# A change to a kernel

A Trainium2 kernel in Tile. Each change is traced through the code before it is run; then its result is given, and at the end why.

## The inputs

From the reference program:

~~~python
D_MODEL = 1024
BATCH = 1
SEQ = 256
DEPTH = 1
N_META = 16
D_MIX = D_MODEL
D_SC = D_MIX // 2
D_CF = D_MIX - D_SC
N_GROUPS_SC = 8
N_GROUPS_CF = 8
SC_WIDTH = 3
CF_WIDTH = 31
D_IN = 3 * D_SC + 2 * D_CF
PEER_HEADS = 8
PEER_N_KEYS = 128
PEER_N_EXPERTS = PEER_N_KEYS * PEER_N_KEYS
PEER_D_KEY = 256
PEER_D_HALF = PEER_D_KEY // 2
PEER_TOPK = 16
PEER_CHUNK = 256
EPS = 1e-6
CHUNK = 64
QBLK = 128
SB_HEADS = 8
SB_HEAD_DIM = D_MODEL // SB_HEADS
DF_HEADS = 8
DF_HEAD_DIM = D_MODEL // (2 * DF_HEADS)
SB_W = SB_HEADS * SB_HEAD_DIM
DF_QK_W = DF_HEADS * 2 * DF_HEAD_DIM
DF_V_W = DF_HEADS * 2 * DF_HEAD_DIM
IN_W = 3 * SB_W + 2 * DF_QK_W + DF_V_W
D_FF = -(-(8 * D_MODEL) // (3 * 256)) * 256
_drawn_inputs = setup_inputs
def setup_inputs(seed=0):
    out = dict(first_inputs(seed))
    for name, value in second_inputs(seed + 1).items():
        if name != "x":
            out[name + "_2"] = value
    return out
def setup_inputs(seed=0):
    import zlib
    import numpy as np
    out = dict(_drawn_inputs(seed))
    spreads = {}
    factors = {'out_norm_g_sc': 2.881,
     'b_gate_2': 2.723,
     'lam_q1_2': 3.552,
     'subln_g_2': 2.677,
     'cf_ln_g': 3.081,
     'cf_ln_b': 2.971,
     'out_norm_g_cf': 3.904,
     'norm_ffn_g': 3.926}
    for name, (base, spread) in spreads.items():
        noise = np.random.default_rng([zlib.crc32(name.encode()), seed]).standard_normal(out[name].shape)
        drawn = base * np.exp(spread * noise) if base else spread * noise
        out[name] = __import__('jax').numpy.asarray(drawn.astype(out[name].dtype))
    for name, factor in factors.items():
        out[name] = (out[name] * factor).astype(out[name].dtype)
    return out
~~~

## The kernel

This version passes the check below.

~~~python
from contextlib import ExitStack
import concourse.bass as bass
import concourse.tile as tile
from concourse import mybir
from concourse.masks import make_identity
from concourse._compat import with_exitstack
F32 = mybir.dt.float32
F32R = mybir.dt.float32r
I32 = mybir.dt.int32
U32 = mybir.dt.uint32
AF = mybir.ActivationFunctionType
ALU = mybir.AluOpType
AX = mybir.AxisListType
PSUM = bass.MemoryType.PSUM
DRAM = bass.MemoryType.DRAM
P = 128
D = 1024
NM = 16
T = 256
L = NM + T
KC = D // P
NH = 8
NK = 128
TOPK = 16
CW = 31
SCW = 3
NFF = 22
EPS = 1e-6
BIG = 1.0e30
NEG_MAX = -3.4028234663852886e38
AHEAD = 400
XN = 1
_VECS = [
    ("norm_mix_g", 8), ("norm_mix_g_2", 8), ("b_gate_2", 16),
    ("sc_conv_w", 12), ("cf_conv_w", 124), ("cf_conv_b", 4), ("cf_ln_g", 4), ("cf_ln_b", 4),
    ("out_norm_g_sc", 4), ("out_norm_g_cf", 4), ("subln_g_2", 1),
]
_OFF, _n = {}, 0
for _name, _w in _VECS:
    _OFF[_name] = _n
    _n += _w
NV = _n
@with_exitstack
def two_blocks(ctx, tc, x, feats, vecs, w_in, w_out, w_q, keys, u, v, final_g, meta2, w_in2, lams, w_gate,
               w_br_sb, w_br_df, w_out2, w_fg, w_fu, w_fd, final_g2, gains, out):
    nc = tc.nc
    const = ctx.enter_context(tc.tile_pool(name="const", bufs=1))
    wraw = ctx.enter_context(tc.tile_pool(name="wraw", bufs=5))
    whi = ctx.enter_context(tc.tile_pool(name="whi", bufs=3))
    wlo = ctx.enter_context(tc.tile_pool(name="wlo", bufs=3))
    dram = ctx.enter_context(tc.tile_pool(name="dram", bufs=1, space=DRAM))
    pacc = ctx.enter_context(tc.tile_pool(name="pacc", bufs=1, space=PSUM))
    pmm = ctx.enter_context(tc.tile_pool(name="pmm", bufs=4, space=PSUM))
    def phase(name):
        st = ExitStack()
        pool = st.enter_context(tc.tile_pool(name=name, bufs=1, reuse_waits="tile"))
        return st, pool
    def mm_tile(name):
        return pmm.tile([P, 512], F32, tag="mm", name=name)
    turn = [0]
    def at_tile(name):
        turn[0] += 1
        return pacc.tile([P, 512], F32, tag=f"a{turn[0] % 4}", name=name)
    def acc_tiles(name):
        return [pacc.tile([P, 512], F32, tag=f"a{i}", name=f"{name}{i}") for i in range(4)]
    def rows(ap, i):
        return ap[i * P:(i + 1) * P, :]
    units = []
    for c in range(4):
        units += [rows(w_in, 16 + c), rows(w_in, 12 + c)]
    for c in range(4):
        units += [rows(w_in, 8 + c), rows(w_in, c), rows(w_in, 4 + c)]
    units += [rows(w_out, c) for c in range(8)]
    ROUTE = 10
    nu = 0
    for hd in range(NH):
        units += [rows(w_q, 2 * hd), rows(w_q, 2 * hd + 1)]
        units += [rows(u, nu + j) for j in range(ROUTE)]
        nu += ROUTE
    units += [rows(u, i) for i in range(nu, NK)]
    units += [rows(v, i) for i in range(NK)]
    for base in (0, 24):
        for hd in range(NH):
            units += [rows(w_in2, base + hd), rows(w_in2, base + 8 + hd), rows(w_in2, base + 16 + hd)]
    units += [rows(w_gate, m) for m in range(16)]
    units += [rows(w_br_sb, m) for m in range(KC)]
    units += [rows(w_br_df, 0)]
    for m in range(1, KC):
        units += [rows(w_br_df, m), rows(w_out2, m - 1)]
    units += [rows(w_out2, KC - 1)]
    units += [rows(w_fg, 0), rows(w_fu, 0)]
    for m in range(1, NFF):
        units += [rows(w_fg, m), rows(w_fu, m), rows(w_fd, m - 1)]
    units += [rows(w_fd, NFF - 1)]
    loaded, ready, used = [], [], [0]
    held, latest = [], {}
    def queued(after):
        st = ExitStack()
        for i in after:
            st.enter_context(tc.issue_after(i.ins))
        return st
    def load_to(n):
        while len(loaded) < min(n, len(units)):
            i = len(loaded)
            raw = wraw.tile([P, D], F32, tag="raw", name=f"raw{i}")
            nc.sync.dma_start(raw, units[i])
            loaded.append(raw)
    def split_to(n):
        while len(ready) < min(n, len(units)):
            i = len(ready)
            with queued(held):
                hi = whi.tile([P, D], F32R, tag="hi", name=f"hi{i}")
                latest["hi"] = nc.scalar.activation(hi, loaded[i], AF.Copy)
                lo = wlo.tile([P, D], F32R, tag="lo", name=f"lo{i}")
                latest["lo"] = nc.vector.tensor_tensor(lo, loaded[i], hi.bitcast(F32), op=ALU.subtract)
            ready.append((hi, lo))
    def unit(ahead=2):
        n = used[0]
        used[0] += 1
        load_to(n + 5)
        split_to(n + 1 + ahead)
        held.clear()
        return ready[n]
    def mm_w(ps, a, cols):
        hi, lo = unit()
        ahi, alo = a
        for k in range(KC):
            ks = slice(k * P, (k + 1) * P)
            nc.tensor.matmul(ps, hi[:, ks], ahi[:, k, cols], start=(k == 0), stop=False)
            nc.tensor.matmul(ps, hi[:, ks], alo[:, k, cols], start=False, stop=False)
            nc.tensor.matmul(ps, lo[:, ks], ahi[:, k, cols], start=False, stop=(k == KC - 1))
    def mm_a(acc, ahi, alo, first, last):
        hi, lo = unit(1 if last else 2)
        for t in range(2):
            ts = slice(t * P, (t + 1) * P)
            for b in range(2):
                bs = slice(b * 512, (b + 1) * 512)
                ps = acc[2 * t + b]
                nc.tensor.matmul(ps, ahi[:, ts], hi[:, bs], start=first, stop=False)
                nc.tensor.matmul(ps, ahi[:, ts], lo[:, bs], start=False, stop=False)
                nc.tensor.matmul(ps, alo[:, ts], hi[:, bs], start=False, stop=last)
    def col(name, i):
        o = _OFF[name] + i
        return vec[:, o:o + 1]
    def sq_sum(pool, src, n, name, junk):
        ss = pool.tile([P, 2], F32, tag=f"{name}_ss", name=f"{name}_ss")
        for b in range(2):
            bs = slice(b * 512, (b + 1) * 512)
            nc.scalar.activation(junk[:n, bs], src[:n, bs], AF.Square, accum_out=ss[:n, b:b + 1])
        return ss
    def rstd(ss, n):
        nc.vector.tensor_scalar(ss[:n, 0:1], ss[:n, 0:1], 1.0 / D, EPS, op0=ALU.mult, op1=ALU.add)
        latest["root"] = nc.scalar.activation(ss[:n, 1:2], ss[:n, 1:2], AF.Sqrt, bias=ss[:n, 0:1], scale=1.0 / D)
        nc.vector.reciprocal(ss[:n, 1:2], ss[:n, 1:2])
        return ss[:, 1:2]
    def rms_rstd(pool, src, n, name, junk):
        return rstd(sq_sum(pool, src, n, name, junk), n)
    def norm_feat(xn, src, rs, g, n, dst, c0, name):
        ahi, alo = dst
        for half in range(2):
            hs = slice(half * 512, (half + 1) * 512)
            nc.vector.scalar_tensor_tensor(xn[:n, hs], src[:n, hs], rs[:n], g[:n, hs], op0=ALU.mult, op1=ALU.mult)
            ps = mm_tile(f"tr_{name}_{half}")
            for j in range(4):
                c = 4 * half + j
                nc.tensor.transpose(ps[:, j * n:(j + 1) * n], xn[:n, c * P:(c + 1) * P], ident[:n, :n])
            pj = ps[:, :4 * n].rearrange("p (a b) -> p a b", a=4)
            o = (slice(None), slice(4 * half, 4 * half + 4), slice(c0, c0 + n))
            ends = (nc.scalar.activation(ahi[o], pj, AF.Copy),
                    nc.vector.tensor_tensor(alo[o], pj, ahi[o].bitcast(F32), op=ALU.subtract))
        held[:] = ends
    def meta_tile(pool, src, name):
        m = pool.tile([P, KC, NM], F32, tag=f"{name}_m", name=f"{name}_m")
        nc.sync.dma_start(m, src)
        return m
    def meta_feat(pool, m, gname, dst, name):
        sq = pool.tile([P, KC, NM], F32, tag=f"{name}_q", name=f"{name}_q")
        nc.scalar.activation(sq, m, AF.Square)
        ps = at_tile(f"{name}_s")
        for c in range(KC):
            nc.tensor.matmul(ps[:, :NM], ones, sq[:, c, :], start=(c == 0), stop=(c == KC - 1))
        yield
        rs = pool.tile([P, NM], F32, tag=f"{name}_r", name=f"{name}_r")
        nc.scalar.activation(rs, ps[:, :NM], AF.Sqrt, bias=eps, scale=1.0 / D)
        nc.vector.reciprocal(rs, rs)
        o = _OFF[gname]
        g = vec[:, o:o + KC].unsqueeze(2).broadcast_to((P, KC, NM))
        nc.vector.tensor_tensor(m, m, rs.unsqueeze(1).broadcast_to((P, KC, NM)), op=ALU.mult)
        nc.vector.tensor_tensor(m, m, g, op=ALU.mult)
        nc.scalar.activation(dst[0], m, AF.Copy)
        nc.vector.tensor_tensor(dst[1], m, dst[0].bitcast(F32), op=ALU.subtract)
    def first():
        return tc.high_priority(offset=AHEAD)
    def table(func):
        tc.keep_in_program_order(nc.scalar.preload_act_table(func))
    def gain_row(pool, i, tag, queue):
        g = pool.tile([P, D], F32, tag=tag, name=f"gain{i}")
        queue.dma_start(g, gains[i:i + 1, :].broadcast_to((P, D)))
        return g
    ctx.enter_context(tc.manual_schedule(engines={nc.tensor.engine, nc.sync.engine}))
    s_x, px = phase("px")
    s_c, pc = phase("pc")
    nc.scalar.preload_act_table(AF.Sqrt)
    xt = [px.tile([P, D], F32, tag=f"x{t}", name=f"x{t}") for t in range(2)]
    vec = const.tile([P, NV], F32, tag="vec", name="vec")
    nc.sync.dma_start(vec, vecs)
    xf = pc.tile([P, KC, L], F32, tag="xf", name="xf")
    for c in range(0, KC, 2):
        nc.sync.dma_start(xf[:, c:c + 2, :], feats[:, c:c + 2, :])
        if c == 0:
            load_to(1)
    load_to(5)
    ones = const.tile([P, P], F32, tag="ones", name="ones")
    nc.vector.memset(ones, 1.0)
    eps = const.tile([P, 1], F32, tag="eps", name="eps")
    nc.vector.memset(eps, EPS)
    ident = const.tile([P, P], F32, tag="ident", name="ident")
    make_identity(nc, ident)
    xT = (pc.tile([P, KC, L], F32R, tag="xThi", name="xThi"), pc.tile([P, KC, L], F32R, tag="xTlo", name="xTlo"))
    junk = pc.tile([P, D], F32, tag="junk", name="junk")
    sq = pc.tile([P, KC, L], F32, tag="sq", name="sq")
    for c in range(KC):
        g = col("norm_mix_g", c)
        nc.scalar.activation(xT[0][:, c, :], xf[:, c, :], AF.Copy, scale=g)
        nc.vector.scalar_tensor_tensor(xT[1][:, c, :], xf[:, c, :], g, xT[0][:, c, :].bitcast(F32),
                                       op0=ALU.mult, op1=ALU.subtract)
        if c == 1:
            split_to(1)
        if c % 2:
            nc.scalar.activation(sq[:, c - 1:c + 1, :], xf[:, c - 1:c + 1, :], AF.Square)
    for c in range(2, KC, 2):
        nc.gpsimd.tensor_tensor(sq[:, 0:2, :], sq[:, 0:2, :], sq[:, c:c + 2, :], op=ALU.add)
    nc.gpsimd.tensor_tensor(sq[:, 0, :], sq[:, 0, :], sq[:, 1, :], op=ALU.add)
    rs1 = pc.tile([P, L], F32, tag="rs1", name="rs1")
    rs2 = pc.tile([P, L], F32, tag="rs2", name="rs2")
    def x_norm():
        ps = at_tile("x_ss")
        nc.tensor.matmul(ps[:, :L], ones, sq[:, 0, :], start=True, stop=True)
        with first():
            nc.scalar.activation(rs1, ps[:, :L], AF.Sqrt, bias=eps, scale=1.0 / D)
            nc.vector.reciprocal(rs1, rs1)
        nc.gpsimd.tensor_tensor(rs2, rs1, rs1, op=ALU.mult)
    up = pc.tile([P, 4, CW - 1 + L], F32, tag="up", name="up")
    nc.gpsimd.memset(up[:, :, :CW - 1], 0.0)
    cv = pc.tile([P, 4, SCW - 1 + L], F32, tag="cv", name="cv")
    nc.gpsimd.memset(cv[:, :, :SCW - 1], 0.0)
    bg = pc.tile([P, 4, T], F32, tag="bg", name="bg")
    inv = pc.tile([P, P], F32, tag="inv", name="inv")
    nc.gpsimd.memset(inv, 1.0 / 512)
    gd = dram.tile([NK * NK * T, 1], F32, tag="gd", name="gd")
    zero = pc.tile([P, 1024], F32, tag="zero", name="zero")
    nc.gpsimd.memset(zero, 0.0)
    gz = gd.rearrange("(i p f) o -> i p (f o)", p=P, f=1024)
    zleft = list(range(NK * NK * T // (P * 1024)))
    def zero_fill(n):
        for _ in range(min(n, len(zleft))):
            nc.sync.dma_start(gz[zleft.pop()], zero)
    def proj(name, c0=0):
        zero_fill(1 if used[0] > 2 else 0)
        ps = mm_tile(name)
        mm_w(ps[:, :L - c0], xT, slice(c0, L))
        if used[0] == XN:
            x_norm()
        if used[0] == 15:
            for t in range(2):
                nc.sync.dma_start(xt[t], x[t * P:(t + 1) * P, :])
        drip(DRIP)
        if used[0] > 2:
            more_diag(3)
        return ps
    cf = pc.tile([P, 4, T], F32, tag="cf", name="cf")
    PEC = {2: 8, 3: CW}
    DRIP = 4
    diag = {c: pc.tile([P, n, P], F32, tag=f"diag{c}", name=f"diag{c}") for c, n in PEC.items()}
    taps = []
    def conv_vector(c, k):
        src = up[:, c, NM + k:NM + k + T]
        w = col("cf_conv_w", 4 * k + c)
        if k == 0:
            nc.scalar.activation(cf[:, c, :], src, AF.Identity, bias=col("cf_conv_b", c), scale=w)
        else:
            nc.vector.scalar_tensor_tensor(cf[:, c, :], src, w, cf[:, c, :], op0=ALU.mult, op1=ALU.add)
    def drip(n):
        for c, k in taps[:n]:
            conv_vector(c, k)
        del taps[:n]
    dleft = [(c, k) for c in PEC for k in range(PEC[c])]
    def more_diag(n):
        for c, k in dleft[:n]:
            with queued([latest["hi"]]):
                nc.scalar.activation(diag[c][:, k, :], ident, AF.Copy, scale=col("cf_conv_w", 4 * k + c))
        del dleft[:n]
    def conv_tensor(c):
        ps = at_tile(f"conv{c}")
        for k in range(PEC[c]):
            nc.tensor.matmul(ps[:, :T], diag[c][:, k, :], up[:, c, NM + k:NM + k + T], start=(k == 0), stop=(k == PEC[c] - 1))
        nc.scalar.activation(cf[:, c, :], ps[:, :T], AF.Identity, bias=col("cf_conv_b", c))
    for c in range(4):
        pg = proj(f"gg{c}")
        sg = pc.tile([P, L], F32, tag="sg", name=f"sg{c}", bufs=2)
        pa = proj(f"ga{c}")
        nc.vector.tensor_tensor(sg, pg[:, :L], rs1, op=ALU.mult)
        nc.scalar.activation(sg, sg, AF.Sigmoid)
        nc.gpsimd.tensor_tensor(sg, sg, rs1, op=ALU.mult)
        nc.vector.tensor_tensor(up[:, c, CW - 1:], pa[:, :L], sg, op=ALU.mult)
        taps.extend((c, k) for k in range(PEC.get(c, 0), CW))
    ysc = pc.tile([P, 4, T], F32, tag="ysc", name="ysc")
    def short(c):
        pcg = proj(f"cg{c}")
        sc = pc.tile([P, L], F32, tag="sg", name=f"scg{c}", bufs=2)
        nc.vector.tensor_tensor(sc, pcg[:, :L], rs2, op=ALU.mult)
        pxv = proj(f"xv{c}")
        nc.vector.tensor_tensor(cv[:, c, SCW - 1:], pxv[:, :L], sc, op=ALU.mult)
        pbg = proj(f"bg{c}", NM)
        nc.vector.tensor_tensor(bg[:, c, :], pbg[:, :T], rs1[:, NM:], op=ALU.mult)
        nc.vector.tensor_scalar(ysc[:, c, :], cv[:, c, NM:NM + T], col("sc_conv_w", c), None, op0=ALU.mult)
        for k in range(1, SCW):
            nc.vector.scalar_tensor_tensor(ysc[:, c, :], cv[:, c, NM + k:NM + k + T], col("sc_conv_w", 4 * k + c),
                                           ysc[:, c, :], op0=ALU.mult, op1=ALU.add)
        nc.vector.tensor_tensor(ysc[:, c, :], ysc[:, c, :], bg[:, c, :], op=ALU.mult)
    conv_tensor(2)
    short(0)
    short(1)
    short(2)
    conv_tensor(3)
    short(3)
    drip(len(taps))
    m2T = (const.tile([P, KC, NM], F32R, tag="m2hi", name="m2hi"), const.tile([P, KC, NM], F32R, tag="m2lo", name="m2lo"))
    for _ in meta_feat(pc, meta_tile(pc, meta2, "m2"), "norm_mix_g_2", m2T, "m2"):
        pass
    csq = pc.tile([P, 4, T], F32, tag="csq", name="csq")
    def norm_mean():
        mean = at_tile("ln_mean")
        for c in range(4):
            nc.tensor.matmul(mean[:, :T], inv, cf[:, c, :], start=(c == 0), stop=(c == 3))
        for c in range(4):
            nc.vector.tensor_tensor(cf[:, c, :], cf[:, c, :], mean[:, :T], op=ALU.subtract)
            nc.scalar.activation(csq[:, c, :], cf[:, c, :], AF.Square)
    def norm_var():
        var = at_tile("ln_var")
        for c in range(4):
            nc.tensor.matmul(var[:, :T], inv, csq[:, c, :], start=(c == 0), stop=(c == 3))
        rln = pc.tile([P, T], F32, tag="rln", name="rln")
        nc.scalar.activation(rln, var[:, :T], AF.Sqrt, bias=eps)
        nc.vector.reciprocal(rln, rln)
        for c in range(4):
            nc.vector.tensor_tensor(cf[:, c, :], cf[:, c, :], rln, op=ALU.mult)
            nc.scalar.activation(cf[:, c, :], cf[:, c, :], AF.Silu, bias=col("cf_ln_b", c), scale=col("cf_ln_g", c))
    gf = gain_row(pc, 1, "gf", nc.sync)
    h = xt
    for br, (y, gname) in enumerate(((ysc, "out_norm_g_sc"), (cf, "out_norm_g_cf"))):
        ysq = pc.tile([P, 4, T], F32, tag=f"ysq{br}", name=f"ysq{br}")
        yhi = pc.tile([P, 4, T], F32R, tag=f"yhi{br}", name=f"yhi{br}")
        ylo = pc.tile([P, 4, T], F32R, tag=f"ylo{br}", name=f"ylo{br}")
        with first():
            for c in range(4):
                nc.scalar.activation(yhi[:, c, :], y[:, c, :], AF.Copy, scale=col(gname, c))
                nc.vector.scalar_tensor_tensor(ylo[:, c, :], y[:, c, :], col(gname, c), yhi[:, c, :].bitcast(F32),
                                               op0=ALU.mult, op1=ALU.subtract)
            for c in range(4):
                nc.scalar.activation(ysq[:, c, :], y[:, c, :], AF.Square)
        acc = [mm_tile(f"wo{i}") for i in range(4)] if br == 0 else acc_tiles("wo1_")
        for c in range(4):
            zero_fill(2)
            mm_a(acc, yhi[:, c], ylo[:, c], c == 0, c == 3)
            if br == 0 and c == 0:
                with first():
                    norm_mean()
            if br == 0 and c == 1:
                with first():
                    norm_var()
            if c == 2 * br:
                pss = at_tile(f"pss{br}") if br == 0 else mm_tile(f"pss{br}")
                for t in range(2):
                    for c_ in range(4):
                        nc.tensor.matmul(pss[:, t:t + 1], ysq[:, c_, t * P:(t + 1) * P], ones[:, :1],
                                         start=(c_ == 0), stop=(c_ == 3))
                rs = pc.tile([P, 2], F32, tag=f"rsb{br}", name=f"rsb{br}")
                nc.scalar.activation(rs, pss[:, :2], AF.Sqrt, bias=eps, scale=1.0 / 512)
                nc.vector.reciprocal(rs, rs)
        with first():
            for t in range(2):
                for b in range(2):
                    bs = slice(b * 512, (b + 1) * 512)
                    nc.vector.scalar_tensor_tensor(h[t][:, bs], acc[2 * t + b], rs[:, t:t + 1],
                                                   h[t][:, bs], op0=ALU.mult, op1=ALU.add)
    hsave = dram.tile([T, D], F32, tag="hsave", name="hsave")
    hT = (const.tile([P, KC, T], F32R, tag="hThi", name="hThi"), const.tile([P, KC, T], F32R, tag="hTlo", name="hTlo"))
    for t in range(2):
        hn = pc.tile([P, D], F32, tag=f"xn{t}", name=f"hn{t}")
        with first():
            rs = rms_rstd(pc, h[t], P, f"r1_{t}", junk)
            norm_feat(hn, h[t], rs, gf, P, hT, t * P, f"h{t}")
        nc.gpsimd.dma_start(hsave[t * P:(t + 1) * P, :], h[t])
    s_c.close()
    s_x.close()
    s_a, pa = phase("pa")
    act = [pa.tile([P, 4, T], F32, tag=f"act{i}", name=f"act{i}") for i in range(NK // 4)]
    s_r, pr = phase("pr")
    io16 = pr.tile([P, TOPK], F32, tag="io16", name="io16")
    nc.gpsimd.iota(io16, [[1, TOPK]], base=0, channel_multiplier=0, allow_small_or_imprecise_dtypes=True)
    tok = pr.tile([P, 2, TOPK], F32, tag="tok", name="tok")
    nc.gpsimd.iota(tok, [[P, 2], [0, TOPK]], base=0, channel_multiplier=1, allow_small_or_imprecise_dtypes=True)
    rounds = [[]]
    lam = const.tile([P, 1], F32, tag="lam", name="lam")
    sg8 = const.tile([P, 1], F32, tag="sg8", name="sg8")
    def lam_parts():
        lm = pr.tile([P, 4, 64], F32, tag="oh", name="lm")
        nc.gpsimd.dma_start(lm, lams.broadcast_to((P, 4, 64)))
        ls = pr.tile([P, 2], F32, tag="ls", name="ls")
        nc.vector.tensor_tensor(lm[:, 0:4:2], lm[:, 0:4:2], lm[:, 1:4:2], op=ALU.mult)
        nc.vector.tensor_reduce(ls, lm[:, 0:4:2], axis=AX.X, op=ALU.add)
        le = pr.tile([P, 2], F32, tag="le", name="le")
        nc.scalar.activation(le, ls, AF.Exp)
        nc.vector.scalar_tensor_tensor(lam, le[:, 0:1], 0.8 - 0.6, le[:, 1:2], op0=ALU.add, op1=ALU.subtract)
        nc.vector.tensor_scalar(sg8, col("subln_g_2", 0), 1.0 - (0.8 - 0.6), None, op0=ALU.mult)
    def route(hd):
        kt = pr.tile([P, 2, P], F32, tag="kt", name=f"kt{hd}", bufs=2)
        nc.sync.dma_start(kt, keys[:, 2 * hd:2 * hd + 2, :])
        qT = []
        for half in range(2):
            ps = mm_tile(f"q{hd}{half}")
            mm_w(ps[:, :T], hT, slice(0, T))
            q = pr.tile([P, T], F32, tag="qT", name=f"qT{hd}{half}", bufs=2)
            nc.scalar.activation(q, ps[:, :T], AF.Copy)
            qT.append(q)
        yield
        s = pr.tile([P, 2, 2, P], F32, tag="s", name=f"s{hd}", bufs=2)
        pss = mm_tile(f"sc{hd}")
        pv = pss.rearrange("p (t f n) -> p t f n", t=2, f=2)
        for t in range(2):
            for half in range(2):
                nc.tensor.matmul(pv[:, t, half, :], qT[half][:, t * P:(t + 1) * P], kt[:, half, :], start=True, stop=True)
        nc.scalar.activation(s, pv, AF.Copy)
        vv = pr.tile([P, 2, 2, TOPK], F32, tag="vv", name=f"vv{hd}", bufs=2)
        iu = pr.tile([P, 2, 2, TOPK], U32, tag="iu", name=f"iu{hd}", bufs=2)
        def top16(src, val, idx):
            nc.vector.max(val[:, 0:8], src)
            nc.vector.max_index(idx[:, 0:8], val[:, 0:8], src)
            nc.vector.match_replace(src, val[:, 0:8], src, NEG_MAX)
            nc.vector.max(val[:, 8:16], src)
            nc.vector.max_index(idx[:, 8:16], val[:, 8:16], src)
        for t in range(2):
            for half in range(2):
                top16(s[:, t, half, :], vv[:, t, half, :], iu[:, t, half, :])
            yield
        ifl = pr.tile([P, 2, 2, TOPK], F32, tag="ifl", name=f"ifl{hd}", bufs=2)
        nc.vector.tensor_copy(ifl, iu)
        cand = pr.tile([P, 2, TOPK, TOPK], F32, tag="cand", name=f"cand{hd}")
        vals = pr.tile([P, 2, TOPK], F32, tag="vals", name=f"vals{hd}", bufs=2)
        pos = pr.tile([P, 2, TOPK], U32, tag="pos", name=f"pos{hd}", bufs=2)
        for t in range(2):
            nc.vector.tensor_tensor(cand[:, t], vv[:, t, 0, :].unsqueeze(2).broadcast_to((P, TOPK, TOPK)),
                                    vv[:, t, 1, :].unsqueeze(1).broadcast_to((P, TOPK, TOPK)), op=ALU.add)
            top16(cand[:, t].rearrange("p a b -> p (a b)"), vals[:, t, :], pos[:, t, :])
            yield
        pd = pr.tile([P, 2, 2, TOPK], U32, tag="pd", name=f"pd{hd}", bufs=2)
        nc.vector.tensor_scalar(pd[:, 0], pos, 4, None, op0=ALU.logical_shift_right)
        nc.vector.tensor_scalar(pd[:, 1], pos, 15, None, op0=ALU.bitwise_and)
        pf = pr.tile([P, 2, 2, TOPK], F32, tag="pf", name=f"pf{hd}", bufs=2)
        nc.vector.tensor_copy(pf, pd)
        ef = pr.tile([P, 2, 2, TOPK], F32, tag="ef", name=f"ef{hd}", bufs=2)
        io_b = io16.unsqueeze(1).broadcast_to((P, TOPK, TOPK))
        for half in range(2):
            for t in range(2):
                oh = pr.tile([P, TOPK, TOPK], F32, tag="oh", name=f"oh{hd}{half}{t}", bufs=1)
                nc.vector.tensor_tensor(oh, pf[:, half, t, :].unsqueeze(2).broadcast_to((P, TOPK, TOPK)), io_b, op=ALU.is_equal)
                nc.vector.tensor_tensor(oh, oh, ifl[:, t, half, :].unsqueeze(1).broadcast_to((P, TOPK, TOPK)), op=ALU.mult)
                nc.vector.tensor_reduce(ef[:, half, t, :], oh, axis=AX.X, op=ALU.add)
            yield
        af = pr.tile([P, 2, TOPK], F32, tag="af", name=f"af{hd}", bufs=2)
        nc.vector.scalar_tensor_tensor(af, ef[:, 1], float(T), tok, op0=ALU.mult, op1=ALU.add)
        ai = pr.tile([P, 2, TOPK], I32, tag="ai", name=f"ai{hd}", bufs=3)
        nc.vector.scalar_tensor_tensor(ai, ef[:, 0], float(NK * T), af, op0=ALU.mult, op1=ALU.add)
        nmax = pr.tile([P, 2], F32, tag="nmax", name=f"nmax{hd}", bufs=2)
        nc.vector.tensor_scalar(nmax, vals[:, :, 0], -1.0, None, op0=ALU.mult)
        ex = pr.tile([P, 2, TOPK], F32, tag="ex", name=f"ex{hd}", bufs=2)
        sm = pr.tile([P, 2], F32, tag="sm", name=f"sm{hd}", bufs=2)
        for t in range(2):
            nc.scalar.activation(ex[:, t, :], vals[:, t, :], AF.Exp, bias=nmax[:, t:t + 1], accum_out=sm[:, t:t + 1])
        nc.vector.reciprocal(sm, sm)
        gt = pr.tile([P, 2, TOPK], F32, tag="gt", name=f"gt{hd}", bufs=3)
        nc.vector.tensor_tensor(gt, ex, sm.unsqueeze(2).broadcast_to((P, 2, TOPK)), op=ALU.mult)
        for t in range(2):
            done = []
            for s_ in range(TOPK):
                st = nc.gpsimd.indirect_dma_start(
                    out=gd[:, :], out_offset=bass.IndirectOffsetOnAxis(ap=ai[:, t, s_:s_ + 1], axis=0),
                    in_=gt[:, t, s_:s_ + 1], in_offset=None, compute_op=ALU.add)
                for o in done + rounds[-1]:
                    tc.declare_no_dep(st.ins, o.ins, reason="distinct elements")
                done.append(st)
            rounds.append(done)
    def expert_in(i):
        ps = mm_tile(f"u{i}")
        mm_w(ps[:, :T], hT, slice(0, T))
        nc.scalar.activation(act[i // 4][:, i % 4, :], ps[:, :T], AF.Copy)
    for hd in range(NH):
        steps = route(hd)
        next(steps)
        for j in range(ROUTE):
            expert_in(ROUTE * hd + j)
            next(steps, None)
    for i in range(ROUTE * NH, NK - 6):
        expert_in(i)
        if i == ROUTE * NH:
            with queued([latest["hi"], latest["lo"]]):
                lam_parts()
    s_r.close()
    s_v, pv_ = phase("pv")
    gv = gd.rearrange("(c i e t) o -> c e i (t o)", i=4, e=P, t=T)
    wts = {}
    def expert_w(i):
        c, o = divmod(i, 4)
        if o == 0:
            g4 = pv_.tile([P, 4, T], F32, tag="g4", name=f"g4_{c}", bufs=2)
            nc.gpsimd.dma_start(g4, gv[c])
            wts["g"] = g4
        sl = (slice(None), slice(o, o + 2), slice(None))
        a = act[c][sl]
        nc.scalar.activation(a, a, AF.Gelu_apprx_tanh)
        with queued([latest["lo"]]):
            nc.vector.tensor_tensor(a, a, wts["g"][sl], op=ALU.mult)
        hi = pv_.tile([P, 2, T], F32R, tag="w_hi", name=f"w_hi{i}", bufs=2)
        nc.scalar.activation(hi, a, AF.Copy)
        lo = pv_.tile([P, 2, T], F32R, tag="w_lo", name=f"w_lo{i}", bufs=2)
        nc.vector.tensor_tensor(lo, a, hi.bitcast(F32), op=ALU.subtract)
        wts[i] = hi[:, 0, :], lo[:, 0, :]
        wts[i + 1] = hi[:, 1, :], lo[:, 1, :]
    for i in range(NK - 6, NK):
        expert_in(i)
        if i == NK - 4:
            expert_w(0)
    acc = acc_tiles("v")
    for i in range(NK):
        if i % 2 == 0 and i + 2 < NK:
            expert_w(i + 2)
        mm_a(acc, *wts.pop(i), i == 0, i == NK - 1)
        if i == NK - 3:
            table(AF.Sqrt)
    s_v.close()
    s_a.close()
    s_b, pb = phase("pb")
    gb = pb.tile([P, D], F32, tag="ga", name="gb")
    nc.gpsimd.dma_start(gb, final_g.broadcast_to((P, D)))
    gm2 = gain_row(pb, 2, "gb", nc.gpsimd)
    hts = [pb.tile([P, D], F32, tag=f"ht{t}", name=f"ht{t}") for t in range(2)]
    for t in range(2):
        nc.gpsimd.dma_start(hts[t], hsave[t * P:(t + 1) * P, :])
    x2 = [pb.tile([P, D], F32, tag=f"x2{t}", name=f"x2{t}") for t in range(2)]
    junk = pb.tile([P, D], F32, tag="junk", name="junk2")
    s_q, pq = phase("pq")
    xT2 = (pq.tile([P, KC, L], F32R, tag="xT2hi", name="xT2hi"), pq.tile([P, KC, L], F32R, tag="xT2lo", name="xT2lo"))
    for i in range(2):
        nc.scalar.activation(xT2[i][:, :, :NM], m2T[i].bitcast(F32), AF.Copy)
    rss = []
    with first():
        for t in range(2):
            ht = hts[t]
            for b in range(2):
                bs = slice(b * 512, (b + 1) * 512)
                nc.vector.tensor_tensor(ht[:, bs], acc[2 * t + b], ht[:, bs], op=ALU.add)
            s1 = sq_sum(pb, ht, P, f"r2_{t}", junk)
            for b in range(2):
                bs = slice(b * 512, (b + 1) * 512)
                nc.vector.tensor_tensor(ht[:, bs], ht[:, bs], gb[:, bs], op=ALU.mult)
            s2 = sq_sum(pb, ht, P, f"r3_{t}", junk)
            v1 = pb.tile([P, 2], F32, tag=f"v1_{t}", name=f"v1_{t}")
            nc.vector.tensor_tensor(v1[:, 0:1], s1[:, 0:1], s1[:, 1:2], op=ALU.add)
            nc.vector.tensor_scalar(v1[:, 1:2], v1[:, 0:1], EPS / D, EPS * EPS, op0=ALU.mult, op1=ALU.add)
            nc.vector.scalar_tensor_tensor(s2[:, 0:1], s2[:, 0:1], 1.0 / D, v1[:, 1:2], op0=ALU.mult, op1=ALU.add)
            nc.scalar.activation(s2[:, 1:2], s2[:, 1:2], AF.Sqrt, bias=s2[:, 0:1], scale=1.0 / D)
            nc.vector.reciprocal(s2[:, 1:2], s2[:, 1:2])
            norm_feat(x2[t], ht, s2[:, 1:2], gm2, P, xT2, NM + t * P, f"x2{t}")
            rss.append(s1)
    with queued(held):
        for t in range(2):
            nc.vector.tensor_scalar(x2[t], hts[t], rstd(rss[t], P), None, op0=ALU.mult)
    gf2 = gain_row(pb, 3, "ga", nc.gpsimd)
    KT = [(0, P), (P, P), (2 * P, NM)]
    Q0 = [0, 112, 240]
    QS = slice(NM, L)
    osb = (pq.tile([P, NH, T], F32R, tag="osbhi", name="osbhi"), pq.tile([P, NH, T], F32R, tag="osblo", name="osblo"))
    odf = (pq.tile([P, NH, T], F32R, tag="odfhi", name="odfhi"), pq.tile([P, NH, T], F32R, tag="odflo", name="odflo"))
    gate = pq.tile([P, 16, T], F32, tag="gate", name="gate")
    s_sb, psb = phase("psb")
    mneg = []
    for kt, (k0, kn) in enumerate(KT):
        m = psb.tile([P, T - Q0[kt]], F32, tag=f"mneg{kt}", name=f"mneg{kt}")
        nc.gpsimd.memset(m, 0.0)
        nc.gpsimd.affine_select(m[:kn], m[:kn], [[1, T - Q0[kt]]], ALU.is_gt, -BIG, base=NM + Q0[kt] - k0,
                                channel_multiplier=-1)
        mneg.append(m)
    tri = psb.tile([P, P], F32, tag="tri", name="tri")
    nc.gpsimd.affine_select(tri, ones, [[-1, P]], ALU.is_ge, 0.0, base=0, channel_multiplier=1)
    KN = [NM + P, L]
    dist = []
    for t in range(2):
        d = psb.tile([P, KN[t]], F32, tag=f"dist{t}", name=f"dist{t}")
        nc.gpsimd.iota(d, [[1, KN[t]]], base=-(NM + t * P), channel_multiplier=-1, allow_small_or_imprecise_dtypes=True)
        dist.append(d)
    def small_parts():
        for t in range(2):
            nc.scalar.activation(dist[t], dist[t], AF.Abs)
            nc.vector.memset(dist[t][:64, NM + t * P + 64:], BIG)
    def feat(name, width, scale=1.0, tag=None, bufs=2):
        cols = QS if width == T else slice(0, L)
        ps = mm_tile(f"ps_{name}")
        mm_w(ps[:, :width], xT2, cols)
        o = psb.tile([P, width], F32, tag=tag or name, name=name, bufs=bufs)
        nc.scalar.activation(o, ps[:, :width], AF.Copy, scale=scale)
        return o
    def value(name, tag, vt):
        ps = at_tile(f"pv_{name}")
        o = psb.tile([P, 3, P], F32, tag=tag, name=name, bufs=2)
        for kt, (k0, kn) in enumerate(KT):
            nc.tensor.transpose(ps[:kn, kt * P:(kt + 1) * P], vt[:, k0:k0 + kn], ident)
        nc.scalar.activation(o[:, :2, :], ps[:, :2 * P].rearrange("p (a b) -> p a b", a=2), AF.Copy)
        nc.scalar.activation(o[:NM, 2, :], ps[:NM, 2 * P:3 * P], AF.Copy)
        return o
    def stick(hd, q, k, vT):
        zs, sps = [], []
        for kt, (k0, kn) in enumerate(KT):
            n = T - Q0[kt]
            pz = at_tile(f"z{hd}{kt}")
            nc.tensor.matmul(pz[:kn, :n], k[:, k0:k0 + kn], q[:, Q0[kt]:], start=True, stop=True)
            z = psb.tile([P, n], F32, tag=f"z{kt}", name=f"zs{hd}{kt}", bufs=2)
            nc.vector.tensor_tensor(z[:kn], pz[:kn, :n], mneg[kt][:kn], op=ALU.add)
            e = psb.tile([P, n], F32, tag=f"e{kt}", name=f"e{hd}{kt}", bufs=2)
            nc.scalar.activation(e[:kn], z[:kn], AF.Abs)
            nc.scalar.activation(e[:kn], e[:kn], AF.Exp, scale=-1.0)
            nc.scalar.activation(e[:kn], e[:kn], AF.Ln, bias=1.0)
            nc.vector.scalar_tensor_tensor(e[:kn], z[:kn], 0.0, e[:kn], op0=ALU.max, op1=ALU.add)
            zs.append(z)
            sps.append(e)
        yield
        vt = value(f"sv{hd}", "sv", vT)
        yield
        for kt, (k0, kn) in enumerate(KT):
            n = T - Q0[kt]
            ps = at_tile(f"S{hd}{kt}")
            for j in range(kt, 3):
                jn = KT[j][1]
                w = tri if j == kt else ones
                nc.tensor.matmul(ps[:kn, Q0[j] - Q0[kt]:n], w[:jn, :kn], sps[j][:jn], start=(j == kt), stop=(j == 2))
            nc.vector.tensor_tensor(zs[kt][:kn], zs[kt][:kn], ps[:kn, :n], op=ALU.subtract)
            nc.scalar.activation(zs[kt][:kn], zs[kt][:kn], AF.Exp)
        yield
        yield
        po = at_tile(f"po{hd}")
        for kt, (k0, kn) in enumerate(KT):
            nc.tensor.matmul(po[:, Q0[kt]:T], vt[:kn, kt, :], zs[kt][:kn], start=(kt == 0), stop=(kt == 2))
        nc.scalar.activation(osb[0][:, hd, :], po[:, :T], AF.Copy)
        nc.vector.tensor_tensor(osb[1][:, hd, :], po[:, :T], osb[0][:, hd, :].bitcast(F32), op=ALU.subtract)
    od = [psb.tile([P, NH, P], F32, tag=f"od{t}", name=f"od{t}") for t in range(2)]
    def diff(hd, q, k, vT):
        slope = 2.0 ** (-(hd + 1))
        ws = []
        for t in range(2):
            kn = KN[t]
            nm = psb.tile([P, 2], F32, tag="nm", name=f"nm{hd}{t}", bufs=2)
            sm = psb.tile([P, 2], F32, tag="dsm", name=f"dsm{hd}{t}", bufs=2)
            pe = []
            for c in range(2):
                cs = slice(64 * c, 64 * c + 64)
                ps = at_tile(f"ds{hd}{t}{c}")
                nc.tensor.matmul(ps[:, :kn], q[cs, t * P:(t + 1) * P], k[cs, :kn], start=True, stop=True)
                s = psb.tile([P, kn], F32, tag=f"ds{t}{c}", name=f"dss{hd}{t}{c}", bufs=2)
                nc.vector.scalar_tensor_tensor(s, dist[t], -slope, ps[:, :kn], op0=ALU.mult, op1=ALU.add)
                nc.vector.tensor_reduce(nm[:, c:c + 1], s, axis=AX.X, op=ALU.max, negate=True)
                nc.scalar.activation(s, s, AF.Exp, bias=nm[:, c:c + 1], accum_out=sm[:, c:c + 1])
                pe.append(s)
            nc.vector.reciprocal(sm, sm)
            nc.vector.tensor_scalar(pe[1], pe[1], sm[:, 1:2], lam, op0=ALU.mult, op1=ALU.mult)
            nc.vector.scalar_tensor_tensor(pe[0], pe[0], sm[:, 0:1], pe[1], op0=ALU.mult, op1=ALU.subtract)
            ws.append(pe[0])
            if t == 0:
                yield
        vt = value(f"dv{hd}", "dv", vT)
        yield
        yield
        outs = []
        for t in range(2):
            kn = KN[t]
            pw = at_tile(f"pw{hd}{t}")
            wT = psb.tile([P, 3, P], F32, tag="wT", name=f"wT{hd}{t}", bufs=2)
            tl = [(i, k0, min(n, kn - k0)) for i, (k0, n) in enumerate(KT) if k0 < kn]
            for i, k0, n in tl:
                nc.tensor.transpose(pw[:n, i * P:(i + 1) * P], ws[t][:, k0:k0 + n], ident)
            f = len(tl) - 1
            nc.scalar.activation(wT[:, :f, :], pw[:, :f * P].rearrange("p (a b) -> p a b", a=f), AF.Copy)
            nc.scalar.activation(wT[:NM, f, :], pw[:NM, f * P:(f + 1) * P], AF.Copy)
            outs.append((wT, tl))
        yield
        for t, (wT, tl) in enumerate(outs):
            po = at_tile(f"dpo{hd}{t}")
            for i, k0, n in tl:
                nc.tensor.matmul(po[:, :P], wT[:n, i, :], vt[:n, i, :], start=(i == 0), stop=(i == tl[-1][0]))
            nc.scalar.activation(od[t][:, hd, :], po[:, :P], AF.Copy)
    def diff_norm(t):
        sq = psb.tile([P, NH, P], F32, tag="osq", name=f"osq{t}")
        nc.vector.tensor_tensor(sq, od[t], od[t], op=ALU.mult)
        ss = psb.tile([P, NH], F32, tag="oss", name=f"oss{t}", bufs=2)
        nc.vector.tensor_reduce(ss, sq, axis=AX.X, op=ALU.add)
        nc.scalar.activation(ss, ss, AF.Sqrt, bias=eps, scale=1.0 / P)
        nc.vector.reciprocal(ss, ss)
        nc.vector.tensor_tensor(od[t], od[t], ss.unsqueeze(2).broadcast_to((P, NH, P)), op=ALU.mult)
        yield
        yield
        for half in range(2):
            ps = at_tile(f"dtr{t}{half}")
            for j in range(4):
                nc.tensor.transpose(ps[:, j * P:(j + 1) * P], od[t][:, 4 * half + j, :], ident)
            pr4 = ps.rearrange("p (a b) -> p a b", a=4)
            dst = (slice(None), slice(4 * half, 4 * half + 4), slice(t * P, (t + 1) * P))
            nc.scalar.activation(odf[0][dst], pr4, AF.Copy, scale=sg8)
            nc.vector.scalar_tensor_tensor(odf[1][dst], pr4, sg8, odf[0][dst].bitcast(F32), op0=ALU.mult, op1=ALU.subtract)
    running = []
    def advance():
        for g in list(running):
            if next(g, running) is running:
                running.remove(g)
    tc.keep_in_program_order(nc.scalar.preload_act_table_set("natural_log_exp_and_others"))
    for hd in range(NH):
        q = feat(f"sq{hd}", T, scale=float(P) ** -0.5, tag="sq")
        advance()
        k = feat(f"sk{hd}", L, tag="sk")
        advance()
        vT = feat(f"svT{hd}", L, tag="vT")
        running.append(stick(hd, q, k, vT))
        advance()
        if hd == 0:
            with queued([latest["hi"], latest["lo"]]):
                small_parts()
    for hd in range(NH):
        q = feat(f"dq{hd}", T, scale=0.125, tag="dq")
        advance()
        k = feat(f"dk{hd}", L, tag="dk")
        advance()
        vT = feat(f"dvT{hd}", L, tag="vT")
        running.append(diff(hd, q, k, vT))
        advance()
    for m in range(16):
        ps = mm_tile(f"g{m}")
        mm_w(ps[:, :T], xT2, QS)
        nc.scalar.activation(gate[:, m, :], ps[:, :T], AF.Identity, bias=col("b_gate_2", m))
        if m in (6, 7):
            running.append(diff_norm(m - 6))
        advance()
    assert not running
    s_sb.close()
    s_m, pm = phase("pm")
    mg = (pm.tile([P, KC, T], F32R, tag="mghi", name="mghi"), pm.tile([P, KC, T], F32R, tag="mglo", name="mglo"))
    table(AF.Sigmoid)
    for m in range(0, 16, 4):
        nc.scalar.activation(gate[:, m:m + 4, :], gate[:, m:m + 4, :], AF.Sigmoid)
    for m in range(KC):
        ps = mm_tile(f"ysb{m}")
        mm_w(ps[:, :T], osb, slice(0, T))
        nc.vector.tensor_tensor(gate[:, m, :], ps[:, :T], gate[:, m, :], op=ALU.mult)
    acc = acc_tiles("o2")
    for m in range(KC + 1):
        if m < KC:
            ps = mm_tile(f"ydf{m}")
            mm_w(ps[:, :T], odf, slice(0, T))
            nc.vector.tensor_tensor(gate[:, 8 + m, :], ps[:, :T], gate[:, 8 + m, :], op=ALU.mult)
            nc.vector.tensor_tensor(gate[:, m, :], gate[:, m, :], gate[:, 8 + m, :], op=ALU.add)
            nc.scalar.activation(mg[0][:, m, :], gate[:, m, :], AF.Copy)
            nc.vector.tensor_tensor(mg[1][:, m, :], gate[:, m, :], mg[0][:, m, :].bitcast(F32), op=ALU.subtract)
        if m > 0:
            mm_a(acc, mg[0][:, m - 1], mg[1][:, m - 1], m == 1, m == KC)
    table(AF.Sqrt)
    with first():
        for t in range(2):
            for b in range(2):
                bs = slice(b * 512, (b + 1) * 512)
                nc.vector.tensor_tensor(x2[t][:, bs], acc[2 * t + b], x2[t][:, bs], op=ALU.add)
            rs = rms_rstd(pb, x2[t], P, f"r4_{t}", junk)
            norm_feat(hts[t], x2[t], rs, gf2, P, hT, t * P, f"h2{t}")
    s_m.close()
    s_q.close()
    s_f, pf_ = phase("pf")
    gb2 = pb.tile([P, D], F32, tag="gb", name="gb2")
    nc.gpsimd.dma_start(gb2, final_g2.broadcast_to((P, D)))
    acc = acc_tiles("fd")
    prev = None
    for m in range(NFF + 1):
        cur = None
        if m < NFF:
            pg = mm_tile(f"fg{m}")
            mm_w(pg[:, :T], hT, slice(0, T))
            sl = pf_.tile([P, T], F32, tag="sl", name=f"sl{m}", bufs=2)
            nc.scalar.activation(sl, pg[:, :T], AF.Silu)
            pu = mm_tile(f"fu{m}")
            mm_w(pu[:, :T], hT, slice(0, T))
            fa = pf_.tile([P, T], F32, tag="fa", name=f"fa{m}", bufs=2)
            nc.vector.tensor_tensor(fa, pu[:, :T], sl, op=ALU.mult)
            hi = pf_.tile([P, T], F32R, tag="f_hi", name=f"f_hi{m}", bufs=2)
            nc.scalar.activation(hi, fa, AF.Copy)
            lo = pf_.tile([P, T], F32R, tag="f_lo", name=f"f_lo{m}", bufs=2)
            nc.vector.tensor_tensor(lo, fa, hi.bitcast(F32), op=ALU.subtract)
            cur = hi, lo
        if prev:
            mm_a(acc, *prev, m == 1, m == NFF)
        prev = cur
    table(AF.Sqrt)
    for t in range(2):
        for b in range(2):
            bs = slice(b * 512, (b + 1) * 512)
            nc.vector.tensor_tensor(x2[t][:, bs], acc[2 * t + b], x2[t][:, bs], op=ALU.add)
        rs = rms_rstd(pb, x2[t], P, f"r5_{t}", junk)
        o = pf_.tile([P, D], F32, tag=f"o{t}", name=f"o{t}")
        for b in range(2):
            bs = slice(b * 512, (b + 1) * 512)
            nc.vector.scalar_tensor_tensor(o[:, bs], x2[t][:, bs], rs, gb2[:, bs], op0=ALU.mult, op1=ALU.mult)
            nc.sync.dma_start(out[t * P:(t + 1) * P, bs], o[:, bs])
    s_f.close()
    s_b.close()
def _cols(w):
    k, m = w.shape
    return w.reshape(KC, P, m // P, P).transpose(2, 1, 0, 3).reshape(m, k)
def _feat(a):
    return a.reshape(-1, KC, P).transpose(2, 1, 0)
def _vec(a):
    return a.reshape(-1, P).T
def _layout(i):
    import numpy as np
    i = {k: np.asarray(a) for k, a in i.items()}
    arrays = [
        ("x", i["x"][0]),
        ("feats", _feat(np.concatenate([i["meta_tokens"], i["x"][0]], axis=0))),
        ("vecs", np.concatenate([_vec(i[n][0]) for n, _ in _VECS], axis=1)),
        ("w_in", _cols(i["w_in"][0])),
        ("w_out", i["w_out"][0]),
        ("w_q", _cols(i["peer_w_q"][0])),
        ("keys", i["peer_sub_keys"][0].reshape(2 * NH, NK, P).transpose(2, 0, 1)),
        ("u", i["peer_u"][0].reshape(NK, P, KC, P).transpose(0, 3, 2, 1).reshape(NK * P, D)),
        ("v", i["peer_v"][0]),
        ("final_g", i["final_norm_g"].reshape(1, D)),
        ("meta2", _feat(i["meta_2"])),
        ("w_in2", _cols(i["w_in_2"][0])),
        ("lams", np.concatenate([i[n] for n in ("lam_q1_2", "lam_k1_2", "lam_q2_2", "lam_k2_2")], axis=0).reshape(1, 4, 64)),
        ("w_gate", _cols(i["w_gate_2"][0])),
        ("w_br_sb", _cols(i["w_br_sb_2"][0])),
        ("w_br_df", _cols(i["w_br_df_2"][0])),
        ("w_out2", i["w_out_2"][0]),
        ("w_fg", _cols(i["w_ffn_gate_2"][0])),
        ("w_fu", _cols(i["w_ffn_up_2"][0])),
        ("w_fd", i["w_ffn_down_2"][0]),
        ("final_g2", i["norm_final_g_2"].reshape(1, D)),
        ("gains", np.concatenate([i[n] for n in ("norm_mix_g", "norm_ffn_g", "norm_mix_g_2", "norm_ffn_g_2")], axis=0)),
    ]
    return [(n, np.ascontiguousarray(a)) for n, a in arrays]
def kernel(**inputs):
    import concourse.bacc as _bacc
    import concourse.tile as _tile
    from concourse.bass_utils import run_bass_kernel_spmd as _run
    nc = _bacc.Bacc("TRN2", target_bir_lowering=False, num_devices=1)
    arrays, args = {}, []
    for name, a in _layout(inputs):
        arrays[f"in_{name}_dram"] = a
        args.append(nc.dram_tensor(f"in_{name}_dram", a.shape, mybir.dt.from_np(a.dtype), kind="ExternalInput").ap())
    args.append(nc.dram_tensor("out_0_dram", (T, D), F32, kind="ExternalOutput").ap())
    with _tile.TileContext(nc) as tc:
        two_blocks(tc, *args)
    r = _run(nc, [arrays], core_ids=[0])
    return r.results[0]["out_0_dram"].reshape(1, T, D)
~~~

## The check

Each version is built for the chip and then run in the instruction-level simulator with its race detector on. The run must end, and the outputs must be finite and agree with the reference within bounds. A version can fail by a data race, a semaphore race, a deadlock, NaN or inf, wrong values, a read of memory that it has not written, or a refusal by the build. The simulator fills memory that was never written with NaN and refuses most reads of bytes that still belong to an earlier tile. Tile gives a tile its slot at its first write; tiles of one tag take their slots in the order in which the code first writes them, while other ready work may be reordered; a deadlock over slots is found when the kernel is built. The race detector takes semaphore waits and drains, with what follows from them, as order. Queue order serves between TensorE's matmuls and transposes, except in the row-tile case below; on another engine it does not order a compute instruction's write after an earlier compute instruction's read, whatever the distance. It also counts as data races, when nothing orders them, two engines on one PSUM bank and 32-partition quadrant, reads included; two matmuls from different row tiles of one tiling mode into one bank and quadrant; and two Pool instructions in which different Q7 cores both read or both write the same 16 partitions, the cores being counted from each operand's start partition. A wait on an engine's compute instruction covers its earlier compute instructions. Most reads of SBUF or PSUM bytes last written under another tensor's name are refused, padding included.

## Change 1, to the kernel above

~~~diff
--- before.py
+++ after.py
@@ -29,7 +29,7 @@
 BIG = 1.0e30
 NEG_MAX = -3.4028234663852886e38
 AHEAD = 400
-XN = 1
+XN = 2
 _VECS = [
     ("norm_mix_g", 8), ("norm_mix_g_2", 8), ("b_gate_2", 16),
     ("sc_conv_w", 12), ("cf_conv_w", 124), ("cf_conv_b", 4), ("cf_ln_g", 4), ("cf_ln_b", 4),
@@ -269,7 +269,7 @@
             more_diag(3)
         return ps
     cf = pc.tile([P, 4, T], F32, tag="cf", name="cf")
-    PEC = {2: 8, 3: CW}
+    PEC = {2: 16, 3: CW}
     DRIP = 4
     diag = {c: pc.tile([P, n, P], F32, tag=f"diag{c}", name=f"diag{c}") for c, n in PEC.items()}
     taps = []
~~~

### Trace

1. The diff, hunk by hunk.
   - `XN = 2`: moves the traced call of `x_norm()` from after the first projection to after the second. It touches the `x_ss` PSUM tile, `rs1` and `rs2`.
   - `PEC = {2: 16, 3: CW}`: `diag[2]` becomes [128, 16, 128], `dleft` grows, the TensorE taps of channel group 2 become 0..15, and its vector taps shrink to 16..30.

2. Does anything read `rs1` before `x_norm` writes it? With c = 0, `pg = proj("gg0")` makes `used[0]` 1, and `pa = proj("ga0")` makes it 2, so `if used[0] == XN:` fires inside that second call. The first reader is `nc.vector.tensor_tensor(sg, pg[:, :L], rs1, op=ALU.mult)`, traced after `pa = proj(...)`. `rs2` is first read in `short(0)`. The writes come earlier, so this closes.

3. Could the later norm starve a slot? `pg` and `pa` hold two of the four `pmm` buffers, while `x_ss` takes tag a1 of `pacc`, still its first use. TensorE follows program order, so the `ones` by `sq[:, 0, :]` matmul comes after the 24 matmuls of `ga0`. Those need only units 0 and 1, whose splits do not depend on `rs1`. No cycle forms.

4. Does the larger `diag[2]` fit? Growth is 8 × 512 = 4096 bytes per partition.
   - Weight pools: (5 + 3 + 3) × 4096 = 45056.
   - `const`: vec 756, ones 512, ident 512, m2 pair 1024, hT pair 16384 and three one-column tiles, about 19300 with padding.
   - `px`: 8192.
   - `pc`: xf, xT pair and sq 34816; junk 4096; rs1 and rs2 2176; up 4832; cv 4384; bg 4096; inv 512; zero 4096; cf 4096; diag 8192 + 15872; sg 2176; ysc 4096; m2 work 1088; csq 4096; rln 1024; gf 4096; the six ysq/yhi/ylo tiles 24576; xn pair 8192; small ones about 128. That is 136640.
   
   The total is about 209188 bytes. The Trainium skill's SBUF page gives about 208 KiB usable, leaving roughly 3.6 KiB. It fits, narrowly.

5. Vector taps of group 2: `range(PEC.get(c, 0), CW)` gives k = 16..30. None has k == 0, so each accumulates onto `cf[:, 2, :]`, which `conv_tensor(2)` writes after projection 8. Are any dripped earlier? Groups 0 and 1 queue 62 taps first. Drips begin at used = 3, four a call, so 24 have gone by used = 8. The group 2 taps come later, so the order holds and each tap is counted once.

6. Are all 16 matrices of `diag[2]` written before `conv_tensor(2)`? `dleft = [(c, k) for c in PEC for k in range(PEC[c])]` now holds 16 + 31 = 47 entries, group 2 first. `if used[0] > 2: more_diag(3)` runs for used = 3..8, six calls, 18 entries. That covers (2,0)..(2,15) and (3,0), (3,1). This read closes.

7. Are all 31 of `diag[3]` written before `conv_tensor(3)`? The calls are `short(0)`, `short(1)`, `short(2)`, then `conv_tensor(3)`, then `short(3)`. Each `short` makes three `proj` calls, so used is 17 at `conv_tensor(3)`. Calls at used = 3..17 number 15, and 15 × 3 = 45 entries are consumed. Entries 45 and 46 of the list remain: (3,29) and (3,30). With the old count, 8 + 31 = 39, all were consumed in time.

8. What do the last matmuls read? `for k in range(PEC[c])` runs to k = 30, with `diag[c][:, k, :]` as stationary operand. At k = 29 and 30 those 128 columns have no earlier writer in the trace. Their only writer, `nc.scalar.activation(diag[c][:, k, :], ident, ...)`, is traced in the first `proj` of `short(3)`, used = 18. Tile sees a write after a read there, so it keeps that write behind the matmul and cannot move it ahead. Nothing memsets `diag[3]`.

9. Could those bytes hold something harmless? The tile has its slot from its first write at (3,0), and `pc` is opened before any other phase pool closes. The bytes therefore have no writer under any name and hold the simulator's NaN fill. If the read were let through, the NaN would pass through PSUM into `cf[:, 3, :]`, then `norm_mean` and the output.

10. Weighing: the norm move, the vector taps and the space all close. The certain fault, on every schedule, is the matmul pair for k = 29 and 30 of `conv_tensor(3)` reading two unwritten blocks of `diag3`. It is met before any output comparison. The forecast is a failure by reading never-written memory, with NaN as its consequence if it surfaces later.

Verdict before the run: it reads memory that it has not written, or goes out of bounds (chance of passing: 3 in 100).

### Result

The version read memory that it had not written, or went out of bounds.

~~~text
RuntimeError: Attempt to read data for sbuf tensor diag3_158 (id: 33) accessed memory that's uninitialized
~~~

## Trying a fix

Step 7 of the trace found it: 16 + 31 = 47 entries of `dleft` against 15 calls of `more_diag(3)`. The message's `diag3_158` is `diag[3]`, its uninitialized bytes being blocks 29 and 30. The repair must write both before `conv_tensor(3)`; draining `dleft` there holds for any `PEC`.

~~~diff
--- before.py
+++ after.py
@@ -323,4 +323,5 @@
     short(1)
     short(2)
+    more_diag(len(dleft))
     conv_tensor(3)
     short(3)
~~~

The drain traces the writes of (3,29) and (3,30) before the matmuls that read them, so Tile makes TensorE wait for ScalarE. Both also queue behind the latest `hi` copy, whose slot is freed by matmuls already traced, so no cycle should form. Later `more_diag(3)` calls find an empty list. No tile grows. The remaining risk is a second fault hidden behind this one, in the moved norm or the later phases, and it looks small. Chance of passing: 95 in 100.

The patched version passed the check.

The run confirms that both blocks are written in time with `XN = 2` and 16 TensorE taps kept; the patched version was not run on a chip. It cures the fault and gives up no part of the change. "holds for any `PEC`" is true only of the reads in `conv_tensor(3)`: `conv_tensor(2)` still has only the 18 entries of six calls. With more than 18 taps for group 2 it would need its own drain.

## Why change 1 failed

Most reads of SBUF or PSUM, these matmuls' among them, need an earlier write of the same bytes. The rule is the check's, and the message applies it; the count comes from the code. Before the change 8 + 31 = 39 entries fitted within the 45 issued by then, so the fixed rate of three a call protected `conv_tensor(3)` only by arithmetic. A chip would be harmed too: by the code's order, TensorE would take whatever those bytes hold as two taps' weights for channel group 3 (not run).

The trace in hindsight. Steps 7 and 8 decided it.

One step is false in a detail. Step 2 says "The first reader is `nc.vector.tensor_tensor(sg, pg[:, :L], rs1, op=ALU.mult)`". The first reader is `nc.vector.reciprocal(rs1, rs1)` inside `x_norm`, and the `rs2` multiply there reads it next. Both follow the Sqrt write, so the close stands.

The failing run had already settled the space doubt of step 4, since the build gave a program that ran. The patched version keeps `XN = 2`, so its pass bears out steps 2 and 3 on the moved norm as well, though no run tested that hunk alone.

To carry over. When a tap count feeds a list of writes that is drained a few per call, count the entries issued before each consumer, including consumers later in the same list. Here enlarging group 2 left group 3 two blocks short.
